# A change to a kernel

A Trainium2 kernel in Tile. Each change is traced through the code before it is run; then its result is given, and at the end why.

## The inputs

From the reference program:

~~~python
D_MODEL = 1024
BATCH = 1
SEQ = 512
DEPTH = 1
SSM_WIDTH = D_MODEL // 2
SSM_GROUP = 16
SSM_GROUPS = SSM_WIDTH // SSM_GROUP
SSM_STATE = 64
DT_MIN = 1e-3
DT_MAX = 1e-1
ATTN_HEADS = 8
ATTN_KV_HEADS = 2
HEAD_DIM = 64
ATTN_WIDTH = ATTN_HEADS * HEAD_DIM
IDX_HEADS = 8
IDX_DIM = 32
TOPK_MAX = 256
Q_BLOCK = 128
ROPE_THETA = 10000.0
NEG_BIG = -1e30
PEER_HEADS = 8
PEER_KEYS = 128
PEER_EXPERTS = PEER_KEYS * PEER_KEYS
PEER_KEY_DIM = 128
PEER_TOPK = 16
PEER_CHUNK = 128
NORM_EPS = 1e-6
IN_SPLITS = (SSM_WIDTH, ATTN_WIDTH, ATTN_KV_HEADS * HEAD_DIM, ATTN_KV_HEADS * HEAD_DIM,
             IDX_HEADS * IDX_DIM, IDX_DIM, IDX_HEADS, D_MODEL, D_MODEL)
IN_WIDTH = sum(IN_SPLITS)
kernel_name = "hybrid_s5_dsa_peer_block"
_drawn_inputs = setup_inputs
def setup_inputs(seed: int = 0) -> dict:
    key = jax.random.key(seed)
    ks = jax.random.split(key, 24)
    f32 = jnp.float32
    L, D, G, P, N = DEPTH, D_MODEL, SSM_GROUPS, SSM_STATE, SSM_GROUP
    nrm = lambda k, shape, s: jax.random.normal(k, shape, f32) * s
    x = jax.random.normal(ks[0], (BATCH, SEQ, D), f32)
    norm1_g = 1.0 + nrm(ks[1], (L, D), 0.02)
    w_in = nrm(ks[2], (L, D, IN_WIDTH), D ** -0.5)
    a_re = -0.5 * (1.0 + nrm(ks[3], (L, G, P), 0.01))
    a_im = jnp.broadcast_to(math.pi * jnp.arange(P, dtype=f32), (L, G, P)) + nrm(ks[4], (L, G, P), 0.01)
    log_dt = jax.random.uniform(ks[5], (L, G), f32, math.log(DT_MIN), math.log(DT_MAX))
    b_re = nrm(ks[6], (L, G, P, N), (2.0 * N) ** -0.5)
    b_im = nrm(ks[7], (L, G, P, N), (2.0 * N) ** -0.5)
    c_re = nrm(ks[8], (L, G, N, P), P ** -0.5)
    c_im = nrm(ks[9], (L, G, N, P), P ** -0.5)
    d_skip = nrm(ks[10], (L, SSM_WIDTH), 1.0)
    w_glu = nrm(ks[11], (L, SSM_WIDTH, SSM_WIDTH), SSM_WIDTH ** -0.5)
    w_ssm_up = nrm(ks[12], (L, SSM_WIDTH, D), SSM_WIDTH ** -0.5)
    w_attn_up = nrm(ks[13], (L, ATTN_WIDTH, D), ATTN_WIDTH ** -0.5)
    w_out = nrm(ks[14], (L, D, D), D ** -0.5)
    norm2_g = 1.0 + nrm(ks[15], (L, D), 0.02)
    peer_wq = nrm(ks[16], (L, D, PEER_HEADS * 2 * PEER_KEY_DIM), D ** -0.5)
    peer_k1 = nrm(ks[17], (L, PEER_HEADS, PEER_KEYS, PEER_KEY_DIM), PEER_KEY_DIM ** -0.5)
    peer_k2 = nrm(ks[18], (L, PEER_HEADS, PEER_KEYS, PEER_KEY_DIM), PEER_KEY_DIM ** -0.5)
    peer_u = nrm(ks[19], (L, PEER_EXPERTS, D), D ** -0.5)
    peer_v = nrm(ks[20], (L, PEER_EXPERTS, D), PEER_HEADS ** -0.5)
    norm_f_g = 1.0 + nrm(ks[21], (D,), 0.02)
    return {"x": x, "norm1_g": norm1_g, "w_in": w_in, "a_re": a_re, "a_im": a_im,
            "log_dt": log_dt, "b_re": b_re, "b_im": b_im, "c_re": c_re, "c_im": c_im,
            "d_skip": d_skip, "w_glu": w_glu, "w_ssm_up": w_ssm_up, "w_attn_up": w_attn_up,
            "w_out": w_out, "norm2_g": norm2_g, "peer_wq": peer_wq, "peer_k1": peer_k1,
            "peer_k2": peer_k2, "peer_u": peer_u, "peer_v": peer_v, "norm_f_g": norm_f_g}
def setup_inputs(seed=0):
    import zlib
    import numpy as np
    out = dict(_drawn_inputs(seed))
    spreads = {}
    factors = {'a_re': 200.0,
     'norm_f_g': 20.652,
     'a_im': 28.52,
     'log_dt': 30.248,
     'b_re': 33.376,
     'b_im': 34.304,
     'c_re': 33.48,
     'c_im': 34.928}
    for name, (base, spread) in spreads.items():
        noise = np.random.default_rng([zlib.crc32(name.encode()), seed]).standard_normal(out[name].shape)
        drawn = base * np.exp(spread * noise) if base else spread * noise
        out[name] = __import__('jax').numpy.asarray(drawn.astype(out[name].dtype))
    for name, factor in factors.items():
        out[name] = (out[name] * factor).astype(out[name].dtype)
    return out
~~~

## The kernel

This version passes the check below. Parts that the changes do not touch are left out, as marked.

~~~python
import math
from contextlib import ExitStack
import numpy as np
import concourse.bass as bass
import concourse.tile as tile
from concourse import mybir
from concourse._compat import with_exitstack
from concourse.masks import make_identity
F32 = mybir.dt.float32
F32R = mybir.dt.float32r
F16 = mybir.dt.float16
U32 = mybir.dt.uint32
I32 = mybir.dt.int32
AF = mybir.ActivationFunctionType
ALU = mybir.AluOpType
AX = mybir.AxisListType
PSUM = bass.MemoryType.PSUM
DRAM = bass.MemoryType.DRAM
T = 512
D = 1024
P = 128
NT = T // P
NKD = D // P
HEADS = 8
KEYS = 128
TOPK = 16
IDX_KEEP = 128
EPS = 1e-6
BIG = 1e30
GONE = -3e38
GSC = 2.0 ** 14
ROW_LEN = [16 // (a + 1) for a in range(16)]
ROW_START = [sum(ROW_LEN[:a]) for a in range(16)]
NCAND = sum(ROW_LEN)
TC = 16
NBLK = 9
EPB = 4
NHOLD = 36
STEP = 5.2
@with_exitstack
def block_kernel(ctx, tc, I, out, dbg=None):
    nc = tc.nc
    V, S, G, PE = nc.vector, nc.scalar, nc.gpsimd, nc.tensor
    dma = nc.sync.dma_start
    def dump(name, ap):
        if dbg is not None and name in dbg:
            dma(dbg[name], ap)
    const = ctx.enter_context(tc.tile_pool(name="const", bufs=1))
    dram = ctx.enter_context(tc.tile_pool(name="dram", bufs=1, space=DRAM))
    ident = const.tile([P, P], F32, name="ident")
    make_identity(nc, ident)
    h_d = dram.tile([NT, P, D], F32, name="h_d")
    g_d = dram.tile([(T - P) // TC, P, KEYS * TC], F32, name="g_d")
    hn0_d = dram.tile([P, D], F32, name="hn0_d")
    def split(H, L, src, e=V):
        S.copy(H, src)
        e.tensor_tensor(L, src, H.bitcast(F32), op=ALU.subtract)
    def mm3(ps, parts):
        n = len(parts)
        for i, (wh, wl, xh, xl) in enumerate(parts):
            PE.matmul(ps, wh, xh, start=(i == 0), stop=False)
            PE.matmul(ps, wh, xl, start=False, stop=False)
            PE.matmul(ps, wl, xh, start=False, stop=(i == n - 1))
    def inv_rms(pool, ss, tag):
        ms = pool.tile([P, 1], F32, name="ms", tag=tag + "ms")
        rt = pool.tile([P, 1], F32, name="rt", tag=tag + "rt")
        r = pool.tile([P, 1], F32, name="r", tag=tag + "r")
        V.tensor_scalar(ms, ss, 1.0 / D, EPS, op0=ALU.mult, op1=ALU.add)
        S.activation(rt, ms, AF.Sqrt)
        V.reciprocal(r, rt)
        V.tensor_tensor(rt, r, r, op=ALU.mult)
        V.tensor_tensor(rt, rt, ms, op=ALU.mult)
        V.tensor_scalar(rt, rt, -0.5, 1.5, op0=ALU.mult, op1=ALU.add)
        V.tensor_tensor(r, r, rt, op=ALU.mult)
        return r
    def norm_to(pool, xin, grow, outt, tag):
        ss = pool.tile([P, 1], F32, name="ss", tag=tag + "ss")
        S.activation(outt, xin, AF.Square, accum_out=ss)
        r = inv_rms(pool, ss, tag)
        V.scalar_tensor_tensor(outt, xin, r, grow, op0=ALU.mult, op1=ALU.mult)
    wts = ctx.enter_context(tc.tile_pool(name="wts", bufs=3))
    hn_stack = ctx.enter_context(ExitStack())
    hnp = hn_stack.enter_context(tc.tile_pool(name="hnp", bufs=1))
    sig_d = dram.tile([16, P, T], F32, name="sig_d")
    def tt(o, a, b, op, e=V):
        e.tensor_tensor(o, a, b, op=op)
        return o
    def cmul(orr, oi, ar, ai, br, bi, t1, t2, e=V):
        tt(t1, ar, br, ALU.mult, e)
        tt(t2, ai, bi, ALU.mult, e)
        tt(orr, t1, t2, ALU.subtract, e)
        tt(t1, ar, bi, ALU.mult, e)
        tt(t2, ai, br, ALU.mult, e)
        tt(oi, t1, t2, ALU.add, e)
    with ExitStack() as fr:
        wk = fr.enter_context(tc.tile_pool(name="wk", bufs=2))
        psm = fr.enter_context(tc.tile_pool(name="psm", bufs=5, space=PSUM))
        pst = fr.enter_context(tc.tile_pool(name="pst", bufs=2, space=PSUM))
        pso = fr.enter_context(tc.tile_pool(name="pso", bufs=1, space=PSUM))
        at = fr.enter_context(tc.tile_pool(name="at", bufs=1))
        def mmps():
            return psm.tile([P, 512], F32, name="mm", tag="mm")
        def tps():
            return pst.tile([P, 4, P], F32, name="pt", tag="pt")
        def rtile(shape=(P, 512)):
            return wk.tile(list(shape), F32, name="rp", tag="rope", bufs=4)
        def atile(shape=(P, 512)):
            return wk.tile(list(shape), F32, name="av", tag="att", bufs=5)
        def mtile(shape=(P, 512)):
            return wk.tile(list(shape), F32, name="mg", tag="mg", bufs=4)
        def whalf(src, k0, c0, n):
            raw = wts.tile([P, 4, 256], F32, name="wraw", tag="wraw")
            H = wts.tile([P, 4, 256], F32R, name="wH", tag="wH")
            L = wts.tile([P, 4, 256], F32R, name="wL", tag="wL")
            dma(raw[:, :, :n], src.rearrange("(k p) c -> p k c", p=P)[:, k0:k0 + 4, c0:c0 + n])
            for k in range(0, 4, 2):
                split(H[:, k:k + 2, :n], L[:, k:k + 2, :n], raw[:, k:k + 2, :n])
            return H, L
        def mmh(ps, parts, first, last):
            m = len(parts)
            for i, (wh, wl, xh, xl) in enumerate(parts):
                PE.matmul(ps, wh, xh, start=(first and i == 0), stop=False)
                PE.matmul(ps, wh, xl, start=False, stop=False)
                PE.matmul(ps, wl, xh, start=False, stop=(last and i == m - 1))
        def tok_chunk(src, c0, n, xH, xL, outs):
            for hf in range(2):
                H, L = whalf(src, 4 * hf, c0, n)
                for i in range(NT):
                    ts = slice(i * P, (i + 1) * P)
                    mmh(outs[i], [(xH[:, 4 * hf + k, ts], xL[:, 4 * hf + k, ts], H[:, k, :n], L[:, k, :n])
                                  for k in range(4)], hf == 0, hf == 1)
        def ch_chunk(src, c0, xH, xL, outs, kt=NKD):
            nh = kt // 4
            for hf in range(nh):
                H, L = whalf(src, 4 * hf, c0, 256)
                for c in range(2):
                    cs = slice(c * P, (c + 1) * P)
                    mmh(outs[c], [(H[:, k, cs], L[:, k, cs], xH[:, 4 * hf + k, :], xL[:, 4 * hf + k, :])
                                  for k in range(4)], hf == 0, hf == nh - 1)
        def norm_T(i, src, grow, dH, dL, save=None):
            xn = wts.tile([P, D], F32, name="xn", tag="wH")
            norm_to(wk, src, grow, xn, "n")
            if save is not None:
                dma(save, xn)
            ts = slice(i * P, (i + 1) * P)
            for kk in range(0, NKD, 4):
                pt = tps()
                for k in range(4):
                    PE.transpose(pt[:, k, :], xn[:, (kk + k) * P:(kk + k + 1) * P], ident)
                split(dH[:, kk:kk + 4, ts], dL[:, kk:kk + 4, ts], pt)
        xnH = hnp.tile([P, NKD, T], F32R, name="xnH", tag="H")
        xnL = hnp.tile([P, NKD, T], F32R, name="xnL", tag="L")
        grow = wts.tile([P, D], F32, name="grow", tag="wL")
        for i in range(NT):
            xt = wts.tile([P, D], F32, name="xt", tag="wraw")
            dma(xt, I["x"][i * P:(i + 1) * P, :])
            if i == 0:
                dma(grow, I["norm1_g"].to_broadcast([P, D]))
            norm_T(i, xt, grow, xnH, xnL)
        dump("xnH", xnH.bitcast(F32))
        ropeA = [const.tile([P, NT, 64], F32, name=f"ropeA{i}") for i in range(2)]
        ropeI = [const.tile([P, NT, 32], F32, name=f"ropeI{i}") for i in range(2)]
        for n_, t_ in (("cosA", ropeA[0]), ("sinA", ropeA[1]), ("cosI", ropeI[0]), ("sinI", ropeI[1])):
            dma(t_, I[n_].rearrange("(i p) d -> p i d", p=P))
        def rope(tabs, i, ps, nh, hd, outs):
            xc, xs = rtile(), rtile()
            hf = hd // 2
            pv = ps.rearrange("p (h d) -> p h d", d=hd)
            cv = xc[:, :nh * hd].rearrange("p (h d) -> p h d", d=hd)
            sv = xs[:, :nh * hd].rearrange("p (h d) -> p h d", d=hd)
            co, si = tabs[0][:, i, :], tabs[1][:, i, :]
            tt(cv, pv, co[:, None, :].to_broadcast([P, nh, hd]), ALU.mult)
            tt(sv[:, :, :hf], pv[:, :, hf:], si[:, None, :hf].to_broadcast([P, nh, hf]), ALU.mult)
            tt(sv[:, :, hf:], pv[:, :, :hf], si[:, None, hf:].to_broadcast([P, nh, hf]), ALU.mult)
            for o, lo, hi, rep in outs:
                a, b = cv[:, lo:hi], sv[:, lo:hi]
                if rep > 1:
                    shape = [P, hi - lo, rep, hd]
                    a = a[:, :, None, :].to_broadcast(shape)
                    b = b[:, :, None, :].to_broadcast(shape)
                tt(o, a, b, ALU.add)
        qiT = at.tile([P, 2, T], F32, name="qiT")
        kiT = at.tile([P, T], F32, name="kiT")
        wi = at.tile([P, NT, 8], F32, name="wi")
        qT = at.tile([P, 4, T], F32, name="qT")
        kT = at.tile([P, 2, T], F32, name="kT")
        vv = at.tile([P, NT, P], F32, name="vv")
        bias = [at.tile([P, (i + 1) * P], F32, name=f"bias{i}") for i in range(NT)]
        win = I["w_in"]
        with tc.tile_pool(name="s5", bufs=1) as fp:
            cnt = [0]
            def small(n=16):
                cnt[0] += 1
                return fp.tile([P, n], F32, name=f"sm{cnt[0]}")
            def ld(name, shape):
                t_ = fp.tile([P] + shape, F32, name=name)
                dma(t_, I[name])
                return t_
            are, aim, ldt, dsk = [ld(n_, [16]) for n_ in ("s5_re", "s5_im", "s5_ldt", "s5_dskip")]
            br_, bi_, cr_, ci_ = [ld(n_, [16, 16]) for n_ in ("s5_br", "s5_bi", "s5_cr", "s5_ci")]
            halfpi = const.tile([P, 1], F32, name="halfpi")
# ... lines 202 to 209 left out
            RND = 1.5 * 2.0 ** 23
# ... lines 211 to 220 left out
            ap_r = fp.tile([P, 16, 5], F32, name="ap_r")
            ap_i = fp.tile([P, 16, 5], F32, name="ap_i")
            ap_n = fp.tile([P, 16, 5], F32, name="ap_n")
# ... lines 224 to 231 left out
            rev_r = fp.tile([P, 16, 4], F32, name="rev_r")
            rev_i = fp.tile([P, 16, 4], F32, name="rev_i")
# ... lines 234 to 256 left out
            bbr = fp.tile([P, 16, 16], F32, name="bbr")
            bbi = fp.tile([P, 16, 16], F32, name="bbi")
            def half(shape, tag, name="hf"):
                return fp.tile([P] + shape, F32, name=name, tag=tag)
            def b16(a):
                return a[:, :, None].to_broadcast([P, 16, 16])
            cmul(bbr, bbi, b16(fr_), b16(fi_), br_, bi_, half([16, 16], "vr"), half([16, 16], "vi"))
            NQ = 8
            def s5_tables(q0):
                qs = slice(q0, q0 + NQ)
                def bc_s(a, n=4):
                    return a[:, qs, None, :].to_broadcast([P, NQ, n, 16])
                def bc_c(a, n=4):
                    return a[:, qs, :, None].to_broadcast([P, NQ, n, 16])
                def blockdiag(dst, a, b, op):
                    for j in range(2):
                        ps_ = slice(64 * j, 64 * j + 64)
                        tt(dst[ps_, :, :, 16 * j:16 * j + 16], a[ps_], b[ps_], op)
# ... lines 275 to 328 left out
                return ETr, ETi, Fr, Fi, Tq, Rc, Rs
            def s5_main(q0, tabs, uk, ya):
                ETr, ETi, Fr, Fi, Tq, Rc, Rs = tabs
                qs = slice(q0, q0 + NQ)
# ... lines 333 to 386 left out
            for i, ps in enumerate(pss):
                ts = slice(i * P, (i + 1) * P)
                qik = wk.tile([P, 12, 32], F32, name="qik", tag="qik")
# ... lines 390 to 399 left out
            ua = fp.tile([P, 4, 4, P], F32, name="ua", tag="ua")
# ... lines 401 to 405 left out
            uk = fp.tile([P, 16, P], F32, name="uk", tag="uk")
# ... lines 407 to 410 left out
            for i in range(NT):
                W = (i + 1) * P
                acc = bias[i]
                G.memset(acc, 0.0)
                G.affine_select(acc[:, W - P:], acc[:, W - P:], pattern=[[-1, P]], compare_op=ALU.is_ge,
                                fill=-BIG, base=0, channel_multiplier=1)
                for h in range(8 if i else 0):
                    ps = mmps()
                    rows = slice(32 * (h % 4), 32 * (h % 4) + 32)
# ... lines 420 to 424 left out
            ya = fp.tile([P, 4, 4, P], F32, name="ya", tag="ua")
            s5_main(0, tabs, uk, ya)
            tabs = s5_tables(NQ)
            s5_main(NQ, tabs, uk, ya)
            dump("ya", ya)
            for side in range(2):
                for c0 in range(0, D, 256):
                    pss = [mmps(), mmps()]
                    ch_chunk(win, 1576 + D * side + c0, xnH, xnL, pss)
                    for c in range(2):
                        sg = mtile()
                        S.activation(sg, pss[c], AF.Sigmoid)
                        dma(sig_d[8 * side + c0 // P + c], sg)
            for i in range(1, NT):
                acc = bias[i]
                m8 = wk.tile([P, 8], F32, name="m8", tag="m8")
# ... lines 441 to 466 left out
            ya_d = dram.tile([P, 4, T], F32, name="ya_d")
            dma(ya_d, ya.rearrange("p m s k -> p m (s k)"))
        lt = fr.enter_context(tc.tile_pool(name="late", bufs=1))
        yf = lt.tile([P, 4, T], F32, name="yf", tag="ya")
        dma(yf, ya_d)
        ysH = lt.tile([P, 4, T], F32R, name="ysH", tag="yH")
        ysL = lt.tile([P, 4, T], F32R, name="ysL", tag="yL")
        for m in range(4):
            split(ysH[:, m], ysL[:, m], yf[:, m])
        y2H = lt.tile([P, 4, T], F32R, name="y2H", tag="y2H")
        y2L = lt.tile([P, 4, T], F32R, name="y2L", tag="y2L")
# ... lines 478 to 492 left out
        yaH = lt.tile([P, 4, T], F32R, name="yaH", tag="yH")
        yaL = lt.tile([P, 4, T], F32R, name="yaL", tag="yL")
        for i in range(NT):
            W = (i + 1) * P
            po = pso.tile([P, 8, 64], F32, name="po", tag="po")
            sums = wk.tile([P, 8], F32, name="sums", tag="sums")
            mx = wk.tile([P, 8], F32, name="mx", tag="mx")
            for h in range(8):
# ... lines 501 to 507 left out
                nm = wk.tile([P, 1], F32, name="nm", tag="nm", bufs=3)
# ... lines 509 to 522 left out
            for b in range(4):
                PE.transpose(pt[:, b, :], yt[:, 2 * b:2 * b + 2].rearrange("p a d -> p (a d)"), ident)
            split(yaH[:, :, i * P:(i + 1) * P], yaL[:, :, i * P:(i + 1) * P], pt)
        dump("yaH", yaH.bitcast(F32))
        mgH = lt.tile([P, 8, T], F32R, name="mgH", tag="mgH")
        mgL = lt.tile([P, 8, T], F32R, name="mgL", tag="mgL")
        for c0 in range(0, D, 256):
# ... lines 530 to 533 left out
            for c in range(2):
                m = c0 // P + c
                s1, s2 = rtile(), rtile()
                dma(s1, sig_d[m])
                dma(s2, sig_d[8 + m])
                tt(s1, p1[c], s1, ALU.mult)
                tt(s2, p2[c], s2, ALU.mult)
                tt(s1, s1, s2, ALU.add)
                split(mgH[:, m], mgL[:, m], s1)
        dump("mgH", mgH.bitcast(F32))
        hts = []
        for b in range(2):
            h2 = lt.tile([P, 2, D], F32, name=f"h2{b}", tag="y2H" if b else "y2L")
            dma(h2, I["x"][2 * b * P:2 * (b + 1) * P, :].rearrange("(b p) d -> p b d", p=P))
            hts += [h2[:, 0], h2[:, 1]]
        for c0 in range(0, D, 256):
# ... lines 550 to 553 left out
        grow2 = lt.tile([P, D], F32, name="grow2", tag="ya")
        dma(grow2, I["norm2_g"].to_broadcast([P, D]))
        hnH = hnp.tile([P, NKD, T], F32R, name="hnH", tag="H")
        hnL = hnp.tile([P, NKD, T], F32R, name="hnL", tag="L")
        for i in range(NT):
            dma(h_d[i], hts[i])
            norm_T(i, hts[i], grow2, hnH, hnL, None if i else hn0_d)
        dump("hnH", hnH.bitcast(F32))
    TD = T - P
    etop = ExitStack()
    psu = etop.enter_context(tc.tile_pool(name="psu", bufs=2, space=PSUM))
    blk = etop.enter_context(tc.tile_pool(name="blk", bufs=NBLK))
    keep = etop.enter_context(tc.tile_pool(name="keep", bufs=1))
    def bt(shape, name):
        return blk.tile([P] + shape, F32, name=name, tag="blk")
    class Stream:
        def __init__(self, srcs, ahead):
            self.srcs, self.ahead, self.raws, self.n = srcs, ahead, [], 0
        def fill(self):
            while len(self.raws) < self.ahead and self.n < len(self.srcs):
                raw = wts.tile([P, D], F32, name="raw", tag="wraw")
                dma(raw, self.srcs[self.n])
                self.n += 1
                self.raws.append(raw)
        def next(self, eng):
            self.fill()
            raw = self.raws.pop(0)
            H = wts.tile([P, D], F32R, name="eH", tag="wH")
            L = wts.tile([P, D], F32R, name="eL", tag="wL")
            split(H, L, raw, eng)
            self.fill()
            return H, L
    def u_mm(W, o):
        H, L = W
        ps = psu.tile([P, 512], F32, name="pu", tag="pu")
        mm3(ps[:, :TD], [(H[:, k * P:(k + 1) * P], L[:, k * P:(k + 1) * P], hnH[:, k, P:], hnL[:, k, P:])
                         for k in range(NKD)])
        S.activation(o, ps[:, :TD], AF.Gelu_apprx_tanh)
    vtab = I["peer_v"].rearrange("(i k) d -> k i d", k=KEYS)
    srcs = [I["uT"][e] for e in range(NHOLD)]
    for e in range(KEYS):
        if NHOLD <= e + 1 < KEYS:
            srcs.append(I["uT"][e + 1])
        srcs.append(vtab[e])
    tabs = Stream(srcs, 2)
    eid = keep.tile([P, P], I32, name="eid")
    gate0 = keep.tile([P, P], F32, name="gate0")
    ctx.enter_context(tc.manual_schedule())
    with ExitStack() as up:
        tk = up.enter_context(tc.tile_pool(name="tk", bufs=1))
        psg = up.enter_context(tc.tile_pool(name="psg", bufs=4, space=PSUM))
        psx = up.enter_context(tc.tile_pool(name="psx", bufs=2, space=PSUM))
        starts = tk.tile([P, 16], F16, name="starts")
        sdif = tk.tile([P, 16], F16, name="sdif")
        ranks = tk.tile([P, 16], F16, name="ranks")
        rowc = tk.tile([P, 48], F32, name="rowc")
        dma(rowc, I["rowc"].to_broadcast([P, 48]))
        V.tensor_copy(starts, rowc[:, 0:16])
        V.tensor_copy(sdif, rowc[:, 16:32])
        V.tensor_copy(ranks, rowc[:, 32:48])
        tvs = [tk.tile([P, 16, 16], F32, name=f"tv{i}") for i in range(NT)]
        tis = [tk.tile([P, 16, 16], U32, name=f"ti{i}") for i in range(NT)]
        def best(i, hs, s, v, ix):
            for r in range(2):
                o = slice(8 * r, 8 * r + 8)
                V.max(v[:, o], s)
                V.max_index(ix[:, o], v[:, o], s)
                if r == 0:
                    V.match_replace(s, v[:, o], s, GONE)
        with tc.tile_pool(name="qw", bufs=2) as qw:
            wqv = I["peer_wq"].rearrange("(k p) c -> p k c", p=P)
            def wq_half(x):
                m2, hf = divmod(x, 2)
                raw = wts.tile([P, 4, 256], F32, name="wraw", tag="wraw")
                H = wts.tile([P, 4, 256], F32R, name="wH", tag="wH")
                L = wts.tile([P, 4, 256], F32R, name="wL", tag="wL")
                dma(raw, wqv[:, 4 * hf:4 * hf + 4, 256 * m2:256 * m2 + 256])
                for k in range(0, 4, 2):
                    split(H[:, k:k + 2], L[:, k:k + 2], raw[:, k:k + 2], G)
                return H, L
            def scores(m2, kt, qs):
                for i in range(NT):
                    ps = psx.tile([P, 2, KEYS], F32, name="px", tag="px")
                    for c in range(2):
                        PE.matmul(ps[:, c], qs[c][:, i * P:(i + 1) * P], kt[:, c], start=True, stop=True)
                    sco = tk.tile([P, 2, KEYS], F32, name="sco", tag="sco", bufs=6)
                    S.copy(sco, ps)
                    for c in range(2):
                        hs = 2 * m2 + c
                        best(i, hs, sco[:, c], tvs[i][:, hs], tis[i][:, hs])
            nxt = wq_half(0)
            late = None
            for m2 in range(8):
                kt = qw.tile([P, 2, KEYS], F32, name="kt", tag="kt")
                dma(kt[:, 0], I["k1T"][m2])
                dma(kt[:, 1], I["k2T"][m2])
                pss = [psg.tile([P, 512], F32, name="pg", tag="pg") for _ in range(2)]
                for hf in range(2):
                    H, L = nxt
                    x = 2 * m2 + hf + 1
                    nxt = wq_half(x) if x < 16 else None
                    for c in range(2):
                        cs = slice(c * P, (c + 1) * P)
                        for k in range(4):
                            x = 4 * hf + k
                            PE.matmul(pss[c], H[:, k, cs], hnH[:, x], start=(x == 0), stop=False)
                            PE.matmul(pss[c], H[:, k, cs], hnL[:, x], start=False, stop=False)
                            PE.matmul(pss[c], L[:, k, cs], hnH[:, x], start=False, stop=(x == NKD - 1))
                if late is not None:
                    scores(*late)
                qs = []
                for c in range(2):
                    qt = qw.tile([P, T], F32, name="qt", tag=f"qt{c}")
                    S.copy(qt, pss[c])
                    qs.append(qt)
                late = (m2, kt, qs)
            scores(*late)
        gb = up.enter_context(tc.tile_pool(name="gb", bufs=2))
        iota = gb.tile([P, KEYS, TC], F16, name="iota", bufs=1)
        G.iota(iota, pattern=[[1, KEYS], [0, TC]], base=0, channel_multiplier=0,
               allow_small_or_imprecise_dtypes=True)
        IT, GT, flips = {}, {}, {}
        def select(i):
            tv, ti = tvs[i], tis[i]
            ix = tk.tile([P, 16, 16], F16, name="ix", tag="ix")
            V.tensor_copy(ix, ti)
            df = tk.tile([P, 16, 16], F16, name="df", tag="df")
# ... lines 681 to 683 left out
            cd = tk.tile([P, 8, NCAND], F32, name="cd", tag="cd")
            for a in range(8):
                n_ = ROW_LEN[a]
                tt(cd[:, :, ROW_START[a]:ROW_START[a] + n_], va[:, :, 0, a:a + 1].to_broadcast([P, 8, n_]),
                   va[:, :, 1, :n_], ALU.add)
            tt(cd[:, :, ROW_START[8]:], va[:, :, 0, 8:], va[:, :, 1, 0:1].to_broadcast([P, 8, 8]), ALU.add)
            yield 2.0, None
            sv = tk.tile([P, 8, 16], F32, name="sv", tag="sv")
            si = tk.tile([P, 8, 16], U32, name="si", tag="si")
            for h in range(8):
                best(i, h, cd[:, h], sv[:, h], si[:, h])
                if h % 4 == 3:
                    yield 2.5, None
            pos = tk.tile([P, P], F16, name="pos", tag="pos")
            V.tensor_copy(pos, si.rearrange("p h k -> p (h k)"))
            res = tk.tile([P, 3, P], F32, name="res", tag="res")
            tmp = tk.tile([P, P], F32, name="tmp", tag="tmp")
            b_ = tk.tile([P, P], F16, name="b_", tag="b_")
            dv = df.rearrange("p (h s) k -> p h s k", s=2)
            hk = [P, 64, 16]
            for hh in range(2):
                js = slice(64 * hh, 64 * hh + 64)
                ge = tk.tile([P, 4, 16, 16], F16, name="ge", tag="ge")
                pr = tk.tile([P, 4, 16, 16], F16, name="pr", tag="pr")
                geh = ge.rearrange("p h k r -> p (h k) r")
                prh = pr.rearrange("p h k r -> p (h k) r")
                def lut(side, o):
                    tt(pr, ge, dv[:, 4 * hh:4 * hh + 4, side, None, :].to_broadcast([P, 4, 16, 16]), ALU.mult)
                    V.tensor_reduce(o, prh, axis=AX.X, op=ALU.add)
                tt(geh, pos[:, js, None].to_broadcast(hk), starts[:, None, :].to_broadcast(hk), ALU.is_ge)
                lut(0, res[:, 0, js])
                tt(prh, geh, sdif[:, None, :].to_broadcast(hk), ALU.mult)
                V.tensor_reduce(tmp[:, js], prh, axis=AX.X, op=ALU.add)
                tt(b_[:, js], pos[:, js], tmp[:, js], ALU.subtract)
                yield 4.0, None
                tt(geh, b_[:, js, None].to_broadcast(hk), ranks[:, None, :].to_broadcast(hk), ALU.is_ge)
                lut(1, res[:, 1, js])
                yield 3.0, None
            ex = tk.tile([P, 8, 16], F32, name="ex", tag="ex")
            tt(ex, sv, sv[:, :, 0:1].to_broadcast([P, 8, 16]), ALU.subtract)
            S.activation(ex, ex, AF.Exp)
            sm = tk.tile([P, 8], F32, name="sm", tag="sm")
            V.tensor_reduce(sm, ex, axis=AX.X, op=ALU.add)
            V.reciprocal(sm, sm)
            gd = gate0 if i == 0 else res[:, 2]
            tt(gd.rearrange("p (h k) -> p h k", h=8), ex, sm[:, :, None].to_broadcast([P, 8, 16]), ALU.mult)
            if i == 0:
                V.scalar_tensor_tensor(eid, res[:, 0], float(KEYS), res[:, 1], op0=ALU.mult, op1=ALU.add)
                yield 1.5, None
                return
            def flip():
                pt = psx.tile([P, 3, P], F32, name="px", tag="px")
                for b in range(3):
                    PE.transpose(pt[:, b], res[:, b], ident)
                IT[i] = tk.tile([P, 2, P], F16, name="IT", tag="IT", bufs=2)
                GT[i] = tk.tile([P, 2, P], F16, name="GT", tag="GT", bufs=2)
                S.copy(IT[i], pt[:, 0:2])
                S.activation(GT[i][:, 0], pt[:, 2], AF.Copy, scale=GSC)
                V.scalar_tensor_tensor(GT[i][:, 1], pt[:, 2], GSC, GT[i][:, 0], op0=ALU.mult, op1=ALU.subtract)
            flips[i] = flip
            yield 1.5, lambda: flips.pop(i, int)()
        def build_gates(i, c):
            ts = slice(c * TC, (c + 1) * TC)
            flips.pop(i, int)()
            oh = gb.tile([P, KEYS, 2, TC], F16, name="oh", tag="oh")
            ww = gb.tile([P, KEYS, 2, TC], F16, name="ww", tag="ww")
            shp = [P, KEYS, 2, TC]
            tt(oh, IT[i][:, None, :, ts].to_broadcast(shp), iota[:, :, None, :].to_broadcast(shp), ALU.is_equal)
            tt(ww, oh[:, :, 1:2, :].to_broadcast(shp), GT[i][:, None, :, ts].to_broadcast(shp), ALU.mult)
            def out_():
                stg = gb.tile([P, KEYS, TC], F32, name="stg", tag="stg")
                for t in range(0, TC, 4):
                    pg = psg.tile([P, 4, KEYS], F32, name="pg", tag="pg")
                    for x in range(4):
                        for hl in range(2):
                            PE.matmul(pg[:, x], oh[:, :, 0, t + x], ww[:, :, hl, t + x], start=(hl == 0),
                                      stop=(hl == 1))
                    S.activation(stg[:, :, t:t + 4], pg.rearrange("p x i -> p i x"), AF.Copy, scale=1.0 / GSC)
                S.dma_start(g_d[(i - 1) * (P // TC) + c], stg.rearrange("p i t -> p (i t)"))
            yield 4.5, out_
        def background():
            order = [1, 0, 2, 3]
            yield from select(order[0])
            for x, i in enumerate(order):
                more = select(order[x + 1]) if x + 1 < NT else iter(())
                for c in range(P // TC if i else 0):
                    yield from build_gates(i, c)
                    w = next(more, None)
                    if w:
                        yield w
                yield from more
        bg = background()
        hold = []
        clock = 0.0
        nxt = tabs.next(G)
        tails = []
        for e in range(NHOLD):
            if e % EPB == 0:
                hold.append(bt([EPB, TD], "hold"))
            W = nxt
            nxt = tabs.next(G) if e + 1 < NHOLD else None
            new = []
            while clock < STEP * (e + 1):
                q_ = next(bg, None)
                if q_ is None:
                    break
                clock += q_[0]
                if q_[1] is not None:
                    new.append(q_[1])
            u_mm(W, hold[-1][:, e % EPB])
            for f in tails:
                f()
            tails = new
        for q_ in bg:
            if q_[1] is not None:
                tails.append(q_[1])
        for f in tails:
            f()
    with ExitStack() as vp:
        fin = vp.enter_context(tc.tile_pool(name="fin", bufs=1))
        gp = vp.enter_context(tc.tile_pool(name="gp", bufs=2))
        ap = vp.enter_context(tc.tile_pool(name="ap", bufs=3))
        rp = vp.enter_context(tc.tile_pool(name="rp", bufs=5))
        psv = vp.enter_context(tc.tile_pool(name="psv", bufs=1, space=PSUM))
        acc = [psv.tile([P, 512], F32, name=f"acc{x}") for x in range(6)]
        GRP = 8
        NCH = TD // TC
        gts = {}
        def gates_of(e):
            g = e // GRP
            if g not in gts:
                gts[g] = gp.tile([P, NCH, GRP, TC], F32, name="gt", tag="gt")
                dma(gts[g].rearrange("p c e t -> p c (e t)"),
                    g_d.rearrange("c p x -> p c x")[:, :, g * GRP * TC:(g + 1) * GRP * TC])
            return gts[g][:, :, e % GRP, :]
        def weigh(e, hsrc):
            am = ap.tile([P, TD], F32, name="am", tag="am", bufs=2)
            AH = ap.tile([P, TD], F32R, name="AH", tag="AH")
            AL = ap.tile([P, TD], F32R, name="AL", tag="AL")
            tt(am.rearrange("p (c t) -> p c t", t=TC), hsrc.rearrange("p (c t) -> p c t", t=TC),
               gates_of(e), ALU.mult)
            split(AH, AL, am)
            return AH, AL
        def v_mm(n, W, A):
            AH, AL = A
            H, L = W
            st, sp = n == 0, n == KEYS - 1
            for i in range(NT - 1):
                ts = slice(i * P, (i + 1) * P)
                for c in range(2):
                    cs = slice(512 * c, 512 * c + 512)
                    o = acc[2 * i + c]
                    PE.matmul(o, AH[:, ts], H[:, cs], start=st, stop=False)
                    PE.matmul(o, AH[:, ts], L[:, cs], start=False, stop=False)
                    PE.matmul(o, AL[:, ts], H[:, cs], start=False, stop=sp)
        hn0 = fin.tile([P, D], F32, name="hn0")
        dma(hn0, hn0_d)
        acc0 = fin.tile([P, D], F32, name="acc0g")
        dma(acc0, h_d[0])
        dots = fin.tile([P, P], F32, name="dots")
        ucol = I["peer_u"]
        vcol = I["peer_v"]
        def gathered():
            SG = 16
            for g in range(P // SG):
                for tab in range(2):
                    for j in range(g * SG, (g + 1) * SG, 2):
                        r2 = [rp.tile([P, D], F32, name="rows", tag="rows") for _ in range(2)]
                        for x in range(2):
                            G.indirect_dma_start(
                                out=r2[x], out_offset=None, in_=vcol if tab else ucol,
                                in_offset=bass.IndirectOffsetOnAxis(ap=eid[:, j + x:j + x + 1], axis=0))
                        for x in range(2):
                            r, dj = r2[x], dots[:, j + x:j + x + 1]
                            if tab == 0:
                                V.scalar_tensor_tensor(r, r, 1.0, hn0, op0=ALU.mult, op1=ALU.mult, accum_out=dj)
                            else:
                                V.scalar_tensor_tensor(acc0, r, dj, acc0, op0=ALU.mult, op1=ALU.add)
                        yield
                    if tab == 0:
                        gs = slice(g * SG, (g + 1) * SG)
                        S.activation(dots[:, gs], dots[:, gs], AF.Gelu_apprx_tanh)
                        tt(dots[:, gs], dots[:, gs], gate0[:, gs], ALU.mult)
        gat = gathered()
        n_gat = P
        done = 0
        steps = 2 * KEYS - NHOLD - 12
        pend = None
        uw = None
        for n in range(KEYS):
            un = tabs.next(V) if NHOLD <= n + 1 < KEYS else None
            if n < NHOLD:
                hg = hold[n // EPB][:, n % EPB]
            else:
                hg = ap.tile([P, TD], F32, name="hg", tag="hg", bufs=2)
                u_mm(uw, hg)
            uw = un
            w = (n + 1) if n < NHOLD else NHOLD + 2 * (n + 1 - NHOLD)
            while done < n_gat * w / steps:
                done += 1
                if next(gat, "end") == "end":
                    break
            vw = tabs.next(V)
            A = weigh(n, hg)
            if pend is not None:
                v_mm(*pend)
            pend = (n, vw, A)
        v_mm(*pend)
        for _ in gat:
            pass
        grow3 = wts.tile([P, D], F32, name="grow3", tag="wL")
        dma(grow3, I["norm_f_g"].to_broadcast([P, D]))
        for i in range(NT):
            if i == 0:
                ht = acc0
            else:
                ht = rp.tile([P, D], F32, name="ht", tag="rows")
                dma(ht, h_d[i])
                for c in range(2):
                    cs = slice(512 * c, 512 * c + 512)
                    tt(ht[:, cs], ht[:, cs], acc[2 * (i - 1) + c], ALU.add)
            ot = rp.tile([P, D], F32, name="ot", tag="rows")
            norm_to(fin, ht, grow3, ot, "f")
            dma(out[i * P:(i + 1) * P, :], ot)
    etop.close()
    hn_stack.close()
def _rope(dim):
    pos = np.arange(T, dtype=np.float32)
    inv = np.float32(10000.0) ** (-np.arange(0, dim, 2, dtype=np.float32) / np.float32(dim))
    ang = (pos[:, None] * inv[None, :]).astype(np.float32)
    c, s = np.cos(ang), np.sin(ang)
    return np.concatenate([c, c], 1), np.concatenate([-s, s], 1)
def layout(inputs):
    a = {n: np.asarray(v) for n, v in inputs.items()}
    A = {"x": a["x"][0], "norm1_g": a["norm1_g"], "norm2_g": a["norm2_g"], "norm_f_g": a["norm_f_g"][None]}
    for n in ("w_in", "w_glu", "w_ssm_up", "w_attn_up", "w_out", "peer_wq", "peer_u", "peer_v"):
        A[n] = a[n][0]
    def gp(v):
        return v.reshape(16, 2, 64, -1).transpose(1, 2, 0, 3).reshape(128, 16, -1)
    A["s5_re"] = gp(a["a_re"][0])[:, :, 0]
    A["s5_im"] = gp(a["a_im"][0])[:, :, 0]
# ... lines 925 to 929 left out
    A["cosI"], A["sinI"] = _rope(32)
    A["k1T"] = a["peer_k1"][0].transpose(0, 2, 1)
    A["k2T"] = a["peer_k2"][0].transpose(0, 2, 1)
    A["uT"] = a["peer_u"][0].reshape(128, 128, 8, 128).transpose(1, 3, 2, 0).reshape(128, 128, 1024)
    st = np.array(ROW_START, np.float32)
    A["rowc"] = np.concatenate([st, np.diff(st, prepend=0), np.arange(16, dtype=np.float32)]).astype(np.float32)[None]
    return {n: np.ascontiguousarray(v, dtype=np.float32) for n, v in A.items()}
def kernel(**inputs):
    import concourse.bacc as bacc
    from concourse.bass_utils import run_bass_kernel_spmd
    arrays = layout(inputs)
    nc = bacc.Bacc("TRN2", target_bir_lowering=False, num_devices=1)
    I = {n: nc.dram_tensor(n, v.shape, F32, kind="ExternalInput").ap() for n, v in arrays.items()}
    out = nc.dram_tensor("out", (T, D), F32, kind="ExternalOutput").ap()
    with tile.TileContext(nc) as tc:
        block_kernel(tc, I, out)
    r = run_bass_kernel_spmd(nc, [arrays], core_ids=[0])
    return r.results[0]["out"].reshape(1, T, D)
~~~

## The check

Each version is built for the chip and then run in the instruction-level simulator with its race detector on. The run must end, and the outputs must be finite and agree with the reference within bounds. A version can fail by a data race, a semaphore race, a deadlock, NaN or inf, wrong values, a read of memory that it has not written, or a refusal by the build. The simulator fills memory that was never written with NaN and refuses most reads of bytes that still belong to an earlier tile. Tile gives a tile its slot at its first write; tiles of one tag take their slots in the order in which the code first writes them, while other ready work may be reordered; a deadlock over slots is found when the kernel is built.

## Change 1, to the kernel above

~~~diff
--- before.py
+++ after.py
@@ -36,7 +36,7 @@
 NBLK = 9
 EPB = 4
 NHOLD = 36
-STEP = 5.2
+LEAD = 8.0
 @with_exitstack
 def block_kernel(ctx, tc, I, out, dbg=None):
     nc = tc.nc
@@ -572,15 +572,18 @@
         def fill(self):
             while len(self.raws) < self.ahead and self.n < len(self.srcs):
                 raw = wts.tile([P, D], F32, name="raw", tag="wraw")
-                dma(raw, self.srcs[self.n])
+                src = self.srcs[self.n]
+                dma(raw.rearrange("p (k c) -> p k c", k=4) if len(src.shape) == 3 else raw, src)
                 self.n += 1
                 self.raws.append(raw)
-        def next(self, eng):
+        def next(self, eng, parts=1):
             self.fill()
             raw = self.raws.pop(0)
             H = wts.tile([P, D], F32R, name="eH", tag="wH")
             L = wts.tile([P, D], F32R, name="eL", tag="wL")
-            split(H, L, raw, eng)
+            w = D // parts
+            for x in range(parts):
+                split(H[:, x * w:(x + 1) * w], L[:, x * w:(x + 1) * w], raw[:, x * w:(x + 1) * w], eng)
             self.fill()
             return H, L
     def u_mm(W, o):
@@ -590,7 +593,9 @@
                          for k in range(NKD)])
         S.activation(o, ps[:, :TD], AF.Gelu_apprx_tanh)
     vtab = I["peer_v"].rearrange("(i k) d -> k i d", k=KEYS)
-    srcs = [I["uT"][e] for e in range(NHOLD)]
+    wqv = I["peer_wq"].rearrange("(k p) c -> p k c", p=P)
+    srcs = [wqv[:, 4 * hf:4 * hf + 4, 256 * m2:256 * m2 + 256] for m2 in range(8) for hf in range(2)]
+    srcs += [I["uT"][e] for e in range(NHOLD)]
     for e in range(KEYS):
         if NHOLD <= e + 1 < KEYS:
             srcs.append(I["uT"][e + 1])
@@ -621,16 +626,6 @@
                 if r == 0:
                     V.match_replace(s, v[:, o], s, GONE)
         with tc.tile_pool(name="qw", bufs=2) as qw:
-            wqv = I["peer_wq"].rearrange("(k p) c -> p k c", p=P)
-            def wq_half(x):
-                m2, hf = divmod(x, 2)
-                raw = wts.tile([P, 4, 256], F32, name="wraw", tag="wraw")
-                H = wts.tile([P, 4, 256], F32R, name="wH", tag="wH")
-                L = wts.tile([P, 4, 256], F32R, name="wL", tag="wL")
-                dma(raw, wqv[:, 4 * hf:4 * hf + 4, 256 * m2:256 * m2 + 256])
-                for k in range(0, 4, 2):
-                    split(H[:, k:k + 2], L[:, k:k + 2], raw[:, k:k + 2], G)
-                return H, L
             def scores(m2, kt, qs):
                 for i in range(NT):
                     ps = psx.tile([P, 2, KEYS], F32, name="px", tag="px")
@@ -641,17 +636,21 @@
                     for c in range(2):
                         hs = 2 * m2 + c
                         best(i, hs, sco[:, c], tvs[i][:, hs], tis[i][:, hs])
-            nxt = wq_half(0)
+            nxt = tabs.next(G, 2)
             late = None
+            kts = []
             for m2 in range(8):
-                kt = qw.tile([P, 2, KEYS], F32, name="kt", tag="kt")
-                dma(kt[:, 0], I["k1T"][m2])
-                dma(kt[:, 1], I["k2T"][m2])
+                for y in range(m2 if m2 else 0, min(m2 + 2, 8)):
+                    if y == len(kts):
+                        kt = qw.tile([P, 2, KEYS], F32, name="kt", tag="kt", bufs=4)
+                        dma(kt[:, 0], I["k1T"][y])
+                        dma(kt[:, 1], I["k2T"][y])
+                        kts.append(kt)
+                kt = kts[m2]
                 pss = [psg.tile([P, 512], F32, name="pg", tag="pg") for _ in range(2)]
                 for hf in range(2):
-                    H, L = nxt
-                    x = 2 * m2 + hf + 1
-                    nxt = wq_half(x) if x < 16 else None
+                    H, L = [v.rearrange("p (k c) -> p k c", k=4) for v in nxt]
+                    nxt = tabs.next(G, 2)
                     for c in range(2):
                         cs = slice(c * P, (c + 1) * P)
                         for k in range(4):
@@ -687,13 +686,13 @@
                 tt(cd[:, :, ROW_START[a]:ROW_START[a] + n_], va[:, :, 0, a:a + 1].to_broadcast([P, 8, n_]),
                    va[:, :, 1, :n_], ALU.add)
             tt(cd[:, :, ROW_START[8]:], va[:, :, 0, 8:], va[:, :, 1, 0:1].to_broadcast([P, 8, 8]), ALU.add)
-            yield 2.0, None
+            yield 1.7, None
             sv = tk.tile([P, 8, 16], F32, name="sv", tag="sv")
             si = tk.tile([P, 8, 16], U32, name="si", tag="si")
             for h in range(8):
                 best(i, h, cd[:, h], sv[:, h], si[:, h])
                 if h % 4 == 3:
-                    yield 2.5, None
+                    yield 4.8, None
             pos = tk.tile([P, P], F16, name="pos", tag="pos")
             V.tensor_copy(pos, si.rearrange("p h k -> p (h k)"))
             res = tk.tile([P, 3, P], F32, name="res", tag="res")
@@ -715,10 +714,10 @@
                 tt(prh, geh, sdif[:, None, :].to_broadcast(hk), ALU.mult)
                 V.tensor_reduce(tmp[:, js], prh, axis=AX.X, op=ALU.add)
                 tt(b_[:, js], pos[:, js], tmp[:, js], ALU.subtract)
-                yield 4.0, None
+                yield 5.1, None
                 tt(geh, b_[:, js, None].to_broadcast(hk), ranks[:, None, :].to_broadcast(hk), ALU.is_ge)
                 lut(1, res[:, 1, js])
-                yield 3.0, None
+                yield 3.2, None
             ex = tk.tile([P, 8, 16], F32, name="ex", tag="ex")
             tt(ex, sv, sv[:, :, 0:1].to_broadcast([P, 8, 16]), ALU.subtract)
             S.activation(ex, ex, AF.Exp)
@@ -741,7 +740,7 @@
                 S.activation(GT[i][:, 0], pt[:, 2], AF.Copy, scale=GSC)
                 V.scalar_tensor_tensor(GT[i][:, 1], pt[:, 2], GSC, GT[i][:, 0], op0=ALU.mult, op1=ALU.subtract)
             flips[i] = flip
-            yield 1.5, lambda: flips.pop(i, int)()
+            yield 1.8, lambda: flips.pop(i, int)()
         def build_gates(i, c):
             ts = slice(c * TC, (c + 1) * TC)
             flips.pop(i, int)()
@@ -774,8 +773,7 @@
                 yield from more
         bg = background()
         hold = []
-        clock = 0.0
-        nxt = tabs.next(G)
+        dve, pe = LEAD, 0.0
         tails = []
         for e in range(NHOLD):
             if e % EPB == 0:
@@ -783,20 +781,24 @@
             W = nxt
             nxt = tabs.next(G) if e + 1 < NHOLD else None
             new = []
-            while clock < STEP * (e + 1):
+            while dve < pe + 4.0 or e == NHOLD - 4:
                 q_ = next(bg, None)
                 if q_ is None:
                     break
-                clock += q_[0]
+                dve += q_[0]
                 if q_[1] is not None:
-                    new.append(q_[1])
+                    for f in tails:
+                        f()
+                        pe += 1.85
+                    tails = new
+                    new = [q_[1]]
             u_mm(W, hold[-1][:, e % EPB])
+            pe += 3.95
             for f in tails:
                 f()
+                pe += 1.85
             tails = new
-        for q_ in bg:
-            if q_[1] is not None:
-                tails.append(q_[1])
+            new = []
         for f in tails:
             f()
     with ExitStack() as vp:
@@ -837,9 +839,7 @@
                     PE.matmul(o, AH[:, ts], L[:, cs], start=False, stop=False)
                     PE.matmul(o, AL[:, ts], H[:, cs], start=False, stop=sp)
         hn0 = fin.tile([P, D], F32, name="hn0")
-        dma(hn0, hn0_d)
         acc0 = fin.tile([P, D], F32, name="acc0g")
-        dma(acc0, h_d[0])
         dots = fin.tile([P, P], F32, name="dots")
         ucol = I["peer_u"]
         vcol = I["peer_v"]
@@ -864,6 +864,9 @@
                         gs = slice(g * SG, (g + 1) * SG)
                         S.activation(dots[:, gs], dots[:, gs], AF.Gelu_apprx_tanh)
                         tt(dots[:, gs], dots[:, gs], gate0[:, gs], ALU.mult)
+        gates_of(0)
+        dma(hn0, hn0_d)
+        dma(acc0, h_d[0])
         gat = gathered()
         n_gat = P
         done = 0
@@ -879,11 +882,11 @@
                 u_mm(uw, hg)
             uw = un
             w = (n + 1) if n < NHOLD else NHOLD + 2 * (n + 1 - NHOLD)
-            while done < n_gat * w / steps:
+            while n > 2 and done < n_gat * w / steps:
                 done += 1
                 if next(gat, "end") == "end":
                     break
-            vw = tabs.next(V)
+            vw = tabs.next(G if n < NHOLD and n % 2 else V)
             A = weigh(n, hg)
             if pend is not None:
                 v_mm(*pend)
~~~

### Trace

1. The hunks in order.
 - `STEP` becomes `LEAD`.
 - `Stream.fill` views `raw` as [P,4,256] for 3-D sources. `next` gains `parts` (tags wraw, wH, wL).
 - `srcs` gains 16 `peer_wq` halves in front.
 - `wq_half` goes. The query loop draws from `tabs`. `kt` gets `bufs=4` and is loaded one step ahead.
 - Yield costs change (host numbers only).
 - The hold loop paces by `dve` and `pe`, flushes `tails` at each closure, and drains `bg` at `e == NHOLD - 4` (tags oh, ww, stg, pg, px).
 - `gates_of(0)` moves ahead of the `hn0` and `acc0` loads.
 - Gathering starts at n = 3. Odd n below 36 split V rows on GpSimd.

2. Does every consumer still get its own table? The first `nxt = tabs.next(G, 2)` takes wq half 0.
 - Each of the 16 (m2, hf) trips then draws one more. At m2=0, hf=0 `H, L` are half 0 and `nxt` is half 1. At m2=3, hf=1 (trip 7) half 7 is used and half 8 is drawn. At m2=7, hf=1 half 15 is used and draw 17 returns `uT[0]`.
 - The list order is `for m2 in range(8) for hf in range(2)`, matching the use.
 - The hold loop opens with `W = nxt`, which is `uT[0]`. It draws while `e + 1 < NHOLD`, so `uT[35]` is drawn at e=34.
 - At n=0 the next source is `vtab[0]`. At n=35 they are `uT[36]` then `vtab[35]`, as `un` and `vw` ask. The removed `nxt = tabs.next(G)` is exactly replaced by draw 17.

3. Layout of the new view. `peer_wq` slices have shape [128,4,256]; `uT[e]` and `vtab[e]` have two dims, so `len(src.shape) == 3` tells them apart. The DMA writes `raw.rearrange("p (k c) -> p k c", k=4)`, 1024 fp32 per partition, with partitions in dim 0.
 - With `parts=2`, w = 512: columns 0:512 are k = 0,1 and 512:1024 are k = 2,3. Both halves of H and L are written before matmuls read `H[:, k, cs]` through the same view. No byte is left unwritten.

4. Slots of wraw, wH and wL, three each. `ahead` is 2: `fill` holds two raws, one is popped and split, and the third is loaded.
 - The fourth raw reuses a slot whose readers are the traced `S.copy` and the subtract.
 - H: the current half and `nxt` are two live tiles, and the next draw takes the third slot. At n=35 live tiles are vw34, uT[36], vw35. At n=36 the new `un` takes vw34's slot, freed by `v_mm(*pend)` at n=35. All these waits point backwards in the text.

5. `kt` with four slots. m2=0 loads y=0,1; m2=1 has y=1 (skipped, `len(kts)` is 2) and loads y=2; m2=3 loads y=4 into kt0's slot; m2=6 loads y=7; m2=7 loads nothing.
 - kt0 is last read by `scores(*late)` at m2=1, two trips before y=4. Generally y=m2+1 waits on scores of m2-3, traced in trip m2-2.
 - Space: kt grows from 2 to 4 KiB; qw then holds 12 KiB per partition. `gb`, opened after qw closes, holds 52 KiB (iota 4, oh 16, ww 16, stg 16), so the peak is not raised.

6. Hold loop, first trips. dve=8, pe=0. At e=0, 8 < 4 is false; at e=1, 8 < 7.95 is false; at e=2, 8 < 11.9 pulls from `bg`. Before any pull `u_mm` runs with the first hold tile, which is legal.
 - Does `bg` always finish? At e=32 `or e == NHOLD - 4` loops until `None`. Selects cost 29.7 thrice and 29.4 once; the 24 builds cost 108. By a rough balance about 146 of 226.5 is done by then, so some 14 builds drain in this single trip.

7. Can that drain deadlock over `oh` and `ww`, two slots each? After build k, `tails` is [o(k-1)] and `new` is [o(k)]. Build k+1 writes `oh` into the slot of k-1 before o(k-1) is traced: its yield is what runs `for f in tails`. So the DVE write waits for matmuls later in the text.
 - A lock needs o(k-1) to depend on something behind that write. Its matmuls need oh and ww of k-1, already written by the DVE. `pg` slots are freed by ScalarE copies into `stg`, and `stg` by the ScalarE-queued DMA.
 - PE work ahead of o(k-1) is earlier tails, flips and `u_mm(31)`, whose psu banks are freed by ScalarE gelus. ScalarE work ahead includes `S.activation(ex, ex, AF.Exp)`, which needs a DVE result placed before build k+1.
 - The engine queues therefore hold no cycle. Tile's release depends on all accessors rather than on text position.
 - The old tail shows the order too: by its clock (198 total against 187.2), builds 6 and 7 were traced while o5 sat in `tails`, so build 7 took build 5's slot ahead of o5 in the text.

8. Flips inside the drain. After build (2,7), `tails` is [o6] and `new` is [o7]; the flip yield emits o6 and leaves [o7], [flip]. Build (3,0) calls `flips.pop(i, int)()` first, so IT and GT are written before use. They take the slots of i=1, whose builds are all behind. Its oh slot belongs to (2,6), already emitted.
 - The later lambda finds nothing and calls `int`, harmless. `res` has one slot: flip(2) is emitted at build (2,0), ahead of select(3).

9. The end of the drain. (3,7) leaves tails=[o6], new=[o7]. `u_mm(32)` follows, o6 runs, then at e=33 o7 runs. Nothing is lost although the closing drain loop was removed, and the last `for f in tails` sees an empty list. All 24 `g_d` chunks are written.

10. `gates_of(0)` reads `g_d` on the sync queue. Could sync stall against its own producers? The uT loads the hold loop needs were traced before it, so the producers proceed. `g_d` is a Tile DRAM tile, so the read waits on those writes. `hn0` and `acc0` are loaded after it, but the first `next(gat)` is later, at n=3.

11. Catch-up: at n=3, w=4, 128·4/208 = 2.46, three gather steps. w reaches 208 at n=121, so all 128 steps finish within the loop; `for _ in gat` remains as cover. No column of `dots` is read before its writer.

12. GpSimd splits at n = 1, 3, ..., 35: SBUF fp32 inputs and an SBUF F32R output, no PSUM, which matters because the Trainium skill's PSUM page bars GpSimd from it. Ahead of them on that queue are indirect DMAs waiting for `rows` slots, freed by DVE instructions already traced. Those wait only on work already traced, so no loop forms. Contention for the shared port costs time only.

13. Weighing: arithmetic, source order and PSUM bank counts (2+4+2, then 2+6) stay sound. The riskiest access is the `oh` write in the long drain at e=32. It is closed by `for f in tails: f()` in the same yield, whose matmuls depend on nothing behind that write. The residual doubt is how the manual schedule treats a slot freed by later text. The forecast is a pass.

Verdict before the run: it passes the check (chance of passing: 86 in 100).

### Result

The version passed the check.

## Why change 1 passed

A near version deadlocked:

~~~text
DeadlockException: Deadlock detected!
Tile raw_7956 (needed by I-7957, InstDMACopy from kernel.py::576) is waiting for a slot of tag 'wraw' of pool 'wts' (bufs=3); all of that tag's slots are held by raw_7088, raw_7185, raw_7336.
Tile oh_7228 (needed by I-7230, InstTensorTensor from kernel.py::86) is waiting for a slot of tag 'oh' (without tag= or offset=, a tile's tag is its name) of pool 'gb' (bufs=2); all of that tag's slots are held by oh_7187, oh_7211.
If the tiles on a line above must be live at the same time, raise bufs= for their tag or give some of them another tag.
  line 942, in kernel: with tile.TileContext(nc) as tc:
~~~

From that version to this one:

~~~diff
--- before.py
+++ after.py
@@ -788,5 +788,9 @@
                 dve += q_[0]
                 if q_[1] is not None:
-                    new.append(q_[1])
+                    for f in tails:
+                        f()
+                        pe += 1.85
+                    tails = new
+                    new = [q_[1]]
             u_mm(W, hold[-1][:, e % EPB])
             pe += 3.95
@@ -795,4 +799,5 @@
                 pe += 1.85
             tails = new
+            new = []
         for f in tails:
             f()
@@ -882,5 +887,5 @@
                 if next(gat, "end") == "end":
                     break
-            vw = tabs.next(V)
+            vw = tabs.next(G if n < NHOLD and n % 2 else V)
             A = weigh(n, hg)
             if pend is not None:
~~~

The likeliest place to break was the long drain at `e == NHOLD - 4`. It pulls the remaining builds in one trip, while `oh` and `ww` have two slots each.

The passing lines, `for f in tails: f()`, `tails = new` and `new = [q_[1]]`, run inside the `while`. Build k+1 takes the slot of build k-1, and that build's `out_` matmuls are emitted in the same yield. Nothing ahead of them on PE or ScalarE needs DVE work behind that `oh` write.

The near version had `new.append(q_[1])`, so every `out_` of the drain was emitted only after `u_mm`. The message fits: `oh_7228` waits while `oh_7187` and `oh_7211` hold both slots.

The message does not print the return path. Likely it ran through `flips.pop(i, int)()` in the first build for i = 3: its PE transposes stood ahead of the held matmuls and needed a `res` that DVE writes behind the blocked build. `S.activation(ex, ex, AF.Exp)` blocks ScalarE likewise. The wait of `raw_7956` is likely a consequence.

The rule comes from the code's order and the message: a slot's last readers must not be queued behind work that needs the blocked write.

On a chip. No chip run of this version is shown, and a pass in the simulator leaves that open.

The trace in hindsight. The forecast was right. Step 7 decided it, with steps 8 and 9 carrying the one-closure lag through the flip and out of the drain.

Recounted:
- 17 draws before the hold loop
- `kt` 2 to 4 KiB, and 52 KiB for `gb`
- costs 29.7, 29.4, 108 and 226.5
- the old clock's 198 against 187.2
- 2.46 at n = 3, and w = 208 at n = 121

The "about 146" and "some 14 builds" in step 6 are rough, and nothing rests on them.

The pass settles step 13's doubt for this order: a slot freed by later text is accepted when no queue cycle forms. No step rested on left-out lines.

To carry over. When a paced loop under a manual schedule is changed to drain many producers in one trip, count how many builds are traced before the first deferred reader is emitted, against `bufs`. Then check whether anything queued ahead of that reader on its engines needs work behind the blocked write.
